# A change to a kernel

A Trainium2 kernel in Tile for eight cores. Each change is traced through the code before it is run; then its result is given, and at the end why.

## The inputs

From the reference program:

~~~python
D_MODEL = 2048
BATCH = 1
SEQ = 256
DEPTH = 1
D_FF = 5632
GLA_HEADS = 4
GLA_DK = 128
GLA_DV = 256
GLA_CHUNK = 64
GLA_GATE_RANK = 16
GLA_GATE_NORMALIZER = 16.0
MOBA_HEADS = 8
MOBA_HEAD_DIM = 128
MOBA_BLOCK = 256
MOBA_TOPK = 3
MOBA_QUERY_CHUNK = 16
ALIBI_MAX_BIAS = 8.0
NORM_EPS = 1e-6
GLA_QK_WIDTH = GLA_HEADS * GLA_DK
GLA_V_WIDTH = GLA_HEADS * GLA_DV
MOBA_WIDTH = MOBA_HEADS * MOBA_HEAD_DIM
MIX_WIDTH = GLA_V_WIDTH + MOBA_WIDTH
IN_SIZES = (GLA_QK_WIDTH, GLA_QK_WIDTH, GLA_V_WIDTH, GLA_V_WIDTH, GLA_GATE_RANK, MOBA_WIDTH, MOBA_WIDTH, MOBA_WIDTH)
IN_WIDTH = 2 * GLA_QK_WIDTH + 2 * GLA_V_WIDTH + GLA_GATE_RANK + 3 * MOBA_WIDTH
kernel_name = "hybrid_gla_moba_macaron_layer"
_drawn_inputs = setup_float32
def setup_float32(seed: int = 0) -> dict:
    key = jax.random.key(0)
    ks = jax.random.split(key, 18)
    L = DEPTH
    def normal(k, shape, fan_in):
        return jax.random.normal(k, shape, jnp.float32) * (fan_in ** -0.5)
    def gain(k, shape):
        return 1.0 + 0.05 * jax.random.normal(k, shape, jnp.float32)
    return {
        "x": jax.random.normal(ks[0], (BATCH, SEQ, D_MODEL), jnp.float32),
        "ffn1_pre_norm": gain(ks[1], (L, D_MODEL)),
        "ffn1_w_gate": normal(ks[2], (L, D_MODEL, D_FF), D_MODEL),
        "ffn1_w_up": normal(ks[3], (L, D_MODEL, D_FF), D_MODEL),
        "ffn1_w_down": normal(ks[4], (L, D_FF, D_MODEL), D_FF),
        "ffn1_post_norm": gain(ks[5], (L, D_MODEL)),
        "mix_pre_norm": gain(ks[6], (L, D_MODEL)),
        "w_in": normal(ks[7], (L, D_MODEL, IN_WIDTH), D_MODEL),
        "gla_w_decay_up": normal(ks[8], (L, GLA_GATE_RANK, GLA_QK_WIDTH), GLA_GATE_RANK),
        "gla_b_decay": 0.05 * jax.random.normal(ks[9], (L, GLA_QK_WIDTH), jnp.float32),
        "gla_out_norm": gain(ks[10], (L, GLA_DV)),
        "w_out": normal(ks[11], (L, MIX_WIDTH, D_MODEL), MIX_WIDTH),
        "mix_post_norm": gain(ks[12], (L, D_MODEL)),
        "ffn2_pre_norm": gain(ks[13], (L, D_MODEL)),
        "ffn2_w_gate": normal(ks[14], (L, D_MODEL, D_FF), D_MODEL),
        "ffn2_w_up": normal(ks[15], (L, D_MODEL, D_FF), D_MODEL),
        "ffn2_w_down": normal(ks[16], (L, D_FF, D_MODEL), D_FF),
        "ffn2_post_norm": gain(ks[17], (L, D_MODEL)),
    }
def setup_float32(seed=0):
    import zlib
    import numpy as np
    out = dict(_drawn_inputs(seed))
    spreads = {}
    factors = {'gla_b_decay': 4.357, 'ffn2_post_norm': 3.577}
    for name, (base, spread) in spreads.items():
        noise = np.random.default_rng([zlib.crc32(name.encode()), seed]).standard_normal(out[name].shape)
        drawn = base * np.exp(spread * noise) if base else spread * noise
        out[name] = jnp.asarray(drawn.astype(out[name].dtype))
    for name, factor in factors.items():
        out[name] = (out[name] * factor).astype(out[name].dtype)
    return out
def setup_inputs():
    return {k: jnp.asarray(v).astype(jnp.bfloat16) for k, v in setup_float32(0).items()}
~~~

## The kernel

This version passes the check below. Parts that the changes do not touch are left out, as marked.

~~~python
import contextlib
from collections import deque
import ml_dtypes
import numpy as np
import concourse.bass as bass
from concourse import mybir
from concourse.libnrt import PhysicalAddress
from concourse.replica_groups import get_dma_mask_from_physical, logical_to_physical_core_id
C8 = ("core_a", "core_b", "hbm")
BF = mybir.dt.bfloat16
F32 = mybir.dt.float32
AF = mybir.ActivationFunctionType
ALU = mybir.AluOpType
AX = mybir.AxisListType
GROUPS = [list(range(8))]
D = 2048
LAND = {}
FF = 704
EPS = 1e-6
def input_shard_spec():
    return {
        "ffn1_w_gate": (None, None, C8),
        "ffn1_w_up": (None, None, C8),
        "ffn1_w_down": (None, C8, None),
        "ffn2_w_gate": (None, None, C8),
        "ffn2_w_up": (None, None, C8),
        "ffn2_w_down": (None, C8, None),
        "gla_w_decay_up": (None, None, ("core_a", "core_b")),
        "gla_b_decay": (None, ("core_a", "core_b")),
        "gla_out_norm": (None, "hbm"),
    }
# ... lines 32 to 56 left out
def kernel(tc, ins, outs):
# ... lines 58 to 66 left out
    with contextlib.ExitStack() as es:
        nc.scalar.preload_act_table_set("natural_log_exp_and_others")
        cp = es.enter_context(tc.sbuf_pool(name="const", bufs=1))
        wp = es.enter_context(tc.sbuf_pool(name="weights", bufs=1))
        sp = es.enter_context(tc.sbuf_pool(name="acts", bufs=1))
        tp = es.enter_context(tc.sbuf_pool(name="tmp", bufs=2))
        pgu = es.enter_context(tc.psum_pool(name="pgu", bufs=2))
        pdn = es.enter_context(tc.psum_pool(name="pdn", bufs=4))
        psm = es.enter_context(tc.psum_pool(name="psm", bufs=2))
        xsb = sp.tile([128, 2, D], BF, name="xsb")
        xin = ins["x"][0].rearrange("(h p) d -> p h d", p=128)
        nc.sync.dma_start(out=xsb[:, 0, :], in_=xin[:, 0, :])
        small = cp.tile([128, 144], BF, name="small")
# ... lines 80 to 82 left out
        norms_bf = cp.tile([128, 6, 16], BF, name="norms_bf")
        NORMS = ["ffn1_pre_norm", "ffn1_post_norm", "mix_pre_norm", "mix_post_norm", "ffn2_pre_norm", "ffn2_post_norm"]
        nc.sync.dma_start(out=norms_bf[:, 0, :], in_=ins[NORMS[0]][0].rearrange("(p k) -> p k", p=128))
        nc.sync.dma_start(out=xsb[:, 1, :], in_=xin[:, 1, :])
        fcon = cp.tile([128, f32_np.shape[1]], F32, name="fcon")
        DA = fcon[:, 0:128]
        DB = fcon[:, 128:384]
        UT = fcon[:, 384:512]
        CM = fcon[:, 512:640]
        TM = fcon[:, 640:768]
        ccon = cp.tile([128, 16], F32, name="ccon")
# ... lines 94 to 100 left out
        def blocker(us):
            total, n = us + sum(u for u, _, _ in sent), 0
            while n < len(sent) and total > 3.7:
                total -= sent[n][0]
                n += 1
            return n
        def place(us, ent, mine, dep=None):
            item = [ent, us, mine, 0.0, ent, dep]
            queue.append(item)
            rest = list(queue)
            if not mine:
                rest.remove(item)
                k = len(rest)
                while k and rest[k - 1][4] > ent:
                    k -= 1
                rest.insert(k, item)
                queue[:] = rest
            t = 30.84
            for it in queue:
                it[4] = it[0] if it[5] is None else max(it[0], it[5][3] + 1.75)
                t = it[3] = max(t, it[4]) + it[1]
            dma_t[0] = t
            return item
        def landed(i):
            return [it for it in queue if it[2]][i][3]
        sent = deque()
        def start(us, out, in_, now):
            if now:
                nc.sync.dma_start(out=out, in_=in_)
            else:
                pending.append((us, out, in_))
        def flush(n):
            for _ in range(n):
                us, out, in_ = pending.popleft()
                popped[0] += 1
                nc.sync.dma_start(out=out, in_=in_)
                place(us, 0.0, True)
        def after(inst, other, why):
            tc.add_manual_dep(
                inst.ins,
                other.ins.name,
                mybir.DependencyInfo(mybir.DependencyClass.Sync, mybir.DependencyReason.DATA),
                reason=why,
            )
        def pop():
            us, out, in_ = pending.popleft()
            popped[0] += 1
            d = nc.sync.dma_start(out=out, in_=in_)
            after(d, last[0], "pace")
            if fence[0] is not None:
                after(d, fence[0], "yield to exchange")
            dep = None
            if us > 0.3:
                for _ in range(blocker(us)):
                    dep = sent.popleft()
                if dep is not None:
                    after(d, dep[1], "queue")
            item = place(us, clock[0] + 1.2, True, dep and dep[2])
            if us > 0.3:
                sent.append((us, d, item))
        windows = []
        cur = [0.0]
        def window(at, n):
            windows.append((cur[0] + at, n))
        def pump():
            while pending:
                us = pending[0][0]
                begin = max(dma_t[0], clock[0] + 1.2)
                if us > 0.3:
                    n = blocker(us)
                    if n:
                        begin = max(begin, sent[n - 1][2][3] + 1.75)
                for a, n in sorted(windows):
                    if begin >= a + 0.3:
                        begin = max(begin, a + n)
                    elif begin + us > a - 0.2:
                        return
                if begin > clock[0] + 2.2:
                    return
                pop()
                windows[:] = [w for w in windows if w[0] + w[1] > clock[0]]
        def need(left):
            while len(pending) > left:
                pop()
        def need_block(name):
            while popped[0] < blocks[name]:
                pop()
            return landed(blocks[name] - 1) + 0.5
        def await_block(name):
            for _ in range(40):
                if popped[0] >= blocks[name]:
                    break
                yield ("at", cur[0] + 0.4)
                yield ("none", 0.0)
            yield ("at", need_block(name))
        def need_win(more=0):
            while pending and popped[0] < tail + more:
                pop()
        gnb = cp.tile([128, 128], BF, name="gnb")
        wdb = cp.tile([32, 128], BF, name="wdb")
        wtok_bf = cp.tile([128, 3, 256], BF, name="wtok_bf")
        xtok = cp.tile([128, 2, 256], BF, name="xtok")
# ... lines 203 to 223 left out
        def load_ffn(pre, now):
# ... lines 225 to 227 left out
            tx = wp.tile([128, 16, 768], BF, name="tx")
            ty = wp.tile([128, 16, 640], BF, name="ty")
# ... lines 230 to 238 left out
            for c in range(5):
                w = wp.tile([128, D], BF, name=f"wd{c}")
                r0 = c * 128 + (64 if c >= 2 else 0)
                start(1.6, w[:], wd[r0 : r0 + 128, :], now)
                wds.append(w)
            w = wp.tile([128, 1024], BF, name="wd5")
            for b in range(2):
                half = wd[256:320, :].rearrange("r (a b c) -> r a b c", a=2, b=2)[:, :, b, :]
                start(0.4, w[b * 64 : b * 64 + 64, :].rearrange("r (a c) -> r a c", a=2), half, now)
            wds.append(w)
            return tx, ty, wds
        W1 = load_ffn("ffn1", True)
        w_in = ins["w_in"][0]
        WMV, WGL, WF1, WGV, WF2, WGG = 0, 128, 144, 272, 528, 784
        win = wp.tile([128, 16, 912], BF, name="win")
        wo = wp.tile([128, 2, D], BF, name="wo")
        hd = pid // 2
        SLOPE = ccon[:, 0:1]
        PSC = ccon[:, 1:2]
        par = pid % 2
        blocks = {}
        def load_win(us, name, dst, off, n, step, small=()):
            small = list(small)
            for a in range(0, 16, step):
                src = w_in[:, off : off + n] if isinstance(off, int) else w_in[:, bass.ds(off, n)]
                src = src.rearrange("(p k) n -> p k n", p=128)[:, a : a + step, :]
                start(us, win[:, a : a + step, dst : dst + n], src, False)
                if small:
                    tiny(small.pop(0))
            blocks[name] = len(pending)
        def tiny(i):
            us, o, v = consts[i]
            start(us, o, v, False)
# ... lines 272 to 287 left out
        onesf = cp.tile([128, 128], F32, name="onesf")
        nc.gpsimd.memset(onesf[:], 1.0)
        epst = cp.tile([128, 1], F32, name="epst")
        nc.gpsimd.memset(epst[:], EPS)
        lnh = cp.tile([128, 1], F32, name="lnh")
        nc.gpsimd.memset(lnh[:], float(np.log(0.5)))
        def rsqrt(out, in_, n, mul=1.0):
            nc.scalar.activation(out, in_, AF.Ln, bias=epst[:], scale=1.0 / n)
            nc.scalar.activation(out, out, AF.Exp, scale=-0.5, bias=0.0 if mul == 1.0 else lnh[:])
        nw = cp.tile([128, 6, 16], F32, name="nw")
        nc.scalar.copy(nw[:, 0, :], norms_bf[:, 0, :])
        def nwb(i):
            return nw[:, i, :].unsqueeze(2).to_broadcast([128, 16, 16])
        class PE:
            @staticmethod
            def matmul(*a, **kw):
                last[0] = nc.tensor.matmul(*a, **kw)
            @staticmethod
            def transpose(*a, **kw):
                last[0] = nc.tensor.transpose(*a, **kw)
# ... lines 308 to 311 left out
        GAP = {"none": 0.0, "pe": 0.0, "dve": 0.07, "act": 0.07, "pool": 0.05}
        class Stream:
            def __init__(self, prio, gen, at):
                self.prio, self.gen, self.end, self.eng, self.key, self.slot = prio, gen, at, None, None, None
                self.step()
            def step(self):
                while True:
                    try:
                        req = next(self.gen)
                    except StopIteration:
                        streams.remove(self)
                        return
                    if isinstance(req, dict):
                        self.req = req
                        return
                    kind, val = req
                    if kind == "at":
                        self.end, self.eng = max(self.end, val), None
                        cur[0] = self.end
                    elif kind == "until":
                        self.key, self.req = val, None
                        return
                    elif kind == "take":
                        self.slot, self.req = val, None
                        return
                    else:
                        self.req = {kind: val}
                        return
            def when(self):
                t = 0.0
                for e in self.req:
                    r = self.end
                    if self.eng is not None:
                        r += GAP[e] if e == self.eng else (0.2 if self.eng == "pe" else 0.13)
                    t = max(t, r, eng[e])
                return t
        def spawn(prio, gen):
            streams.append(None)
            st = Stream.__new__(Stream)
            streams[-1] = st
            st.__init__(prio, gen, cur[0])
        slots = {"sm": [0.0, 0.0]}
        def give(kind):
            slots[kind].append(cur[0])
        def run():
            while streams:
                best = None
                for st in sorted(streams, key=lambda q: q.prio):
                    if st.slot is not None:
                        if not slots[st.slot]:
                            continue
                        at = slots[st.slot].pop(0)
                        if at > st.end:
                            st.end, st.eng = at, None
                        st.slot = None
                        cur[0] = st.end
                        st.step()
                        best = False
                        break
                    if st.key is not None:
                        if st.key not in done:
                            continue
                        st.end, st.eng, st.key = max(st.end, done[st.key]), None, None
                        cur[0] = st.end
                        st.step()
                        best = False
                        break
                    k = (st.when(), st.prio)
                    if best is None or k < best[0]:
                        best = (k, st)
                if best is False:
                    continue
                t0, st = best[0][0], best[1]
                clock[0] = max(clock[0], t0)
                pump()
                longest = 0.0
                for e, c in st.req.items():
                    if e == "pe":
                        tick = int(t0 / 3.413)
                        cols[tick] = cols.get(tick, 0.0) + c * 1950.0
                        if cols.get(tick - 1, 0.0) < 3060.0:
                            c *= 1.625
                    eng[e] = t0 + c
                    longest = max(longest, c)
                st.eng = next(iter(st.req)) if len(st.req) == 1 else "dve"
                st.end = t0 + longest
                cur[0] = st.end
                st.step()
        def arrival(name, us):
            at = max(cur[0] + 0.5, LAND.get(name, 0.0) - 0.75 - us)
            for w in sorted(windows):
                if w[0] + w[1] > at - 1.0:
                    windows.remove(w)
                    break
            return place(us, at, False)[3] + 0.75 + (1.0 if name[-1] == "1" else 0.2)
        xT = sp.tile([128, 16, 256], BF, name="xT")
        selq = cp.tile([128, 8, 128], BF, name="selq")
        nc.gpsimd.memset(selq[:], 0.0)
        for j in range(8):
            nc.gpsimd.tensor_copy(selq[:, j, j::8], sel)
        htok = [xtok[:, h, :] for h in range(2)]
        hres = [sp.tile([128, 16, 16], F32, name=f"hres{h}") for h in range(2)]
        rbc1 = sp.tile([128, 256], F32, name="rbc1")
        rcol1 = [sp.tile([128, 1], F32, name=f"rcol1_{h}") for h in range(2)]
        def evac_x(pt, h, g):
            c = h * 128
            if (h, g) in ((0, 1), (1, 1), (1, 3)):
                yield ("act", 1.1)
                for k in range(4):
                    nc.scalar.mul(xT[:, g * 4 + k, c : c + 128], pt[:, k, :], nw[:, 0, g * 4 + k : g * 4 + k + 1])
                nc.scalar.copy(hres[h][:, g * 4 : g * 4 + 4, :], pt[:, :, bass.ds(spid * 16, 16)])
# ... lines 423 to 431 left out
        def startup():
            ssqs = []
            yield ("at", 3.9)
            for h in range(2):
                for g in range(4):
                    yield ("pe", 0.27)
                    if h == 0 or g >= 2:
                        pt = pdn.tile([128, 4, 128], BF, name="dn")
                    else:
                        pt = psm.tile([128, 4, 128], BF, name="sm")
# ... lines 442 to 444 left out
                    if h == 1 and g == 0:
                        yield ("at", 5.7)
                    if h == 1 and g >= 1:
                        yield ("at", 7.3 + 0.7 * (g - 1))
            done["xT"] = 8.2
            yield ("at", 8.9)
            for h in range(2):
                yield ("act", 1.9)
                ssq = tp.tile([128, 1], F32, name="xssq")
                junk = tp.tile([128, D], BF, name="src")
                nc.scalar.activation(junk[:], xsb[:, h, :], AF.Square, accum_out=ssq[:])
                ssqs.append(ssq)
            dgs = []
            for h in range(2):
                yield ("dve", 0.2)
                dg = tp.tile([128, 128], F32, name="dg")
                nc.vector.tensor_scalar(dg[:], idb, ssqs[h][:], None, op0=ALU.mult)
                dgs.append(dg)
            yield ("pe", 0.44)
            pbs = []
            for h in range(2):
                pb = psm.tile([128, 128], F32, name="sm")
                PE.matmul(pb[:], lhsT=onesf[:], rhs=dgs[h][:], start=True, stop=True)
                pbs.append(pb)
            yield ("act", 0.95)
            for h in range(2):
                rsqrt(rbc1[:, h * 128 : h * 128 + 128], pbs[h][:], D)
            done["rbc1"] = cur[0]
            yield ("act", 0.6)
            for h in range(2):
                rsqrt(rcol1[h][:], ssqs[h][:], D)
            yield ("at", 34.0)
            yield ("act", 0.6)
            yield from await_block("norms")
            for i, sc in enumerate([1.0, 0.5, 1.0, 1.0, 1.0, 0.5]):
                if i:
                    nc.scalar.mul(nw[:, i, :], norms_bf[:, i, :], sc)
            yield ("at", 46.0)
            yield from await_block("gg")
            yield ("act", 0.2)
            nc.scalar.copy(gnw[:], gnb[:])
        def gu_weight(W, b, which, k):
            tx, ty, _ = W
            if b == 5:
                return tx[:, k, 256:384]
            if b < 2:
                return (tx if which == 0 else ty)[:, k, b * 128 : b * 128 + 128]
            if which == 0:
                return ty[:, k, b * 128 : b * 128 + 128]
            return tx[:, k, 128 + b * 128 : 256 + b * 128]
        class Both:
            def __init__(self, *parts):
                self.parts = parts
            def __getitem__(self, at):
                rows, which, cols = at
                return self.parts[which][rows, cols]
        nev = [0]
        layer = [1]
        ngu = [2]
        def gu_evac(p, b, n, rbc, aT, col, key=None, slot=None):
# ... lines 505 to 510 left out
            if n0 >= 2:
                yield ("until", f"ev{n0 - 2}")
            if key:
                yield ("until", key)
            big = 1.0 if n == 256 else 0.65
            yield ("dve", 0.34 * big)
            t1 = tp.tile([128, n], F32, name="t1")
            nc.vector.tensor_tensor(t1[0:m, :], g, rbc()[0:m, :], op=ALU.mult)
            yield ("dve", 0.36 * big)
            gm = tp.tile([128, n], F32, name="gm")
            nc.vector.tensor_tensor(gm[0:m, :], t1[0:m, :], u, op=ALU.mult)
            if slot is not None:
                done[f"gu{slot}"] = cur[0]
            yield ("act", 0.3 * big)
            e = tp.tile([128, n], F32, name="e")
# ... lines 526 to 532 left out
            if b == 5:
                nc.vector.tensor_tensor(aT[64:128, b, col : col + n], gm[0:m, :], e[0:m, :], op=ALU.mult)
            done[f"ev{n0}"] = cur[0]
            for cc in range(col, col + n, 128):
                done[f"aT{layer[0]}_{cc}_{b}"] = cur[0]
        def gu_block(W, b, rhs, n, rbc, aT, col, key=None):
            p = None
# ... lines 540 to 543 left out
            for which in range(2 if b < 5 else 1):
                for k0 in range(0, 16, 4):
                    yield ("pe", 4 * n / 1950.0)
                    if p is None:
                        p = pgu.tile([128, 2, n], F32, name="gu")
                    for k in range(k0, k0 + 4):
                        PE.matmul(p[:, which, :], lhsT=gu_weight(W, b, which, k), rhs=rhs(k), start=k == 0, stop=k == 15)
            spawn(2, gu_evac(p, b, n, rbc, aT, col, key, slot))
        def down_evac(src, ps, j, rcol, key):
            yield ({"dve": 0.66, "act": 0.57})
            c = j * 1024
            nc.vector.tensor_scalar(src[:, c : c + 512], ps[2 * j][:], rcol[:], None, op0=ALU.mult)
            fence[0] = nc.scalar.activation(src[:, c + 512 : c + 1024], ps[2 * j + 1][:], AF.Copy, scale=rcol[:])
            done[f"{key}_{j}"] = cur[0]
        def down(W, aT, col, rcol, src, key, early=0, land=None):
            wds = W[2]
            ps = {}
            def mm(c, i):
                if i not in ps:
                    ps[i] = pdn.tile([128, 512], F32, name="dn")
                PE.matmul(
                    ps[i][:], lhsT=aT[:, c, col : col + 128], rhs=wds[c][:, i * 512 : i * 512 + 512], start=c == 0, stop=False
                )
            for c in range(early):
                yield ("until", f"aT{layer[0]}_{col}_{c}")
                if land:
                    yield ("at", land(c))
                yield ("pe", 1.05)
                for i in range(4):
                    mm(c, i)
            for j in range(2):
                for c in range(early, 5):
                    yield ("until", f"aT{layer[0]}_{col}_{c}")
                    if land:
                        yield ("at", land(c))
                    yield ("pe", 0.53)
                    mm(c, 2 * j)
                    mm(c, 2 * j + 1)
                    if j == 1 and c == early:
                        window((5 - early) * 0.53 + 1.5, 1.5)
                yield ("until", f"aT{layer[0]}_{col}_5")
                if land:
                    yield ("at", land(4) + 0.8)
                yield ("pe", 0.37)
                for i in (2 * j, 2 * j + 1):
                    r0 = 64 * (i % 2)
                    PE.matmul(
                        ps[i][:],
                        lhsT=aT[r0 : r0 + 64, 5, col : col + 128],
                        rhs=wds[5][r0 : r0 + 64, j * 512 : j * 512 + 512],
                        start=False,
                        stop=True,
                    )
                spawn(1, down_evac(src, ps, j, rcol, key))
        nex = [0]
        rvs = [sp.tile([128, D], BF, name=f"rv{h}") for h in range(2)]
        def exchange_rs(src, h, stage, lo, hi):
            nex[0] += 1
            rv = xsb[:, h, lo:hi] if stage == 1 else rvs[h][:, lo:hi]
            with tc.collective(replica_groups=GROUPS, shared_outs=[rv], sems=1, stream=f"rs{nex[0]}") as cc:
                inc = cc.remote_dma_broadcast_einops(
                    rv, src[:, lo:hi], remote_sem=cc.sems[0], rearrange="R (S a) c -> S (R a) c"
                )
                cc.wait_inc(cc.sems[0], inc, acquire=[rv])
            return xsb[:, h, :] if stage == 1 else rvs[h][:]
        agt = [sp.tile([128, 1152], F32, name=f"ag_h{h}") for h in range(2)]
        def exchange_ag(pay, n, h, stage):
            nex[0] += 1
            late = xT[:].rearrange("p k t -> p (k t)").bitcast(F32)
            buf = {(0, 0): agt[0][:], (0, 1): agt[1][:], (1, 0): late, (1, 1): agt[0][:], (2, 0): agt[1][:], (2, 1): late}
            ag = buf[stage, h][:, 0 : 8 * n].rearrange("p (r c) -> p r c", r=8)
            with tc.collective(replica_groups=GROUPS, shared_outs=[ag], sems=1, stream=f"ag{nex[0]}") as cc:
                inc = cc.remote_dma_broadcast_einops(ag, pay, remote_sem=cc.sems[0], repeat="R p c -> S p R c")
                cc.wait_inc(cc.sems[0], inc, acquire=[ag])
            return ag
        def colsum(dst, sq):
            return nc.vector.tensor_reduce(dst, sq.rearrange("p k a -> p a k"), axis=AX.X, op=ALU.add)
        def token_norm(rv, h, i, out, ats=(0.0, 0.0)):
            pr = None
            if ats[0] > 0.0 and h == 1:
                pr = pdn.tile([128, 256], F32, name="dn")
                spawn(30, keep_warm(pr[:], lambda: cur[0] > ats[0] - 0.1))
            for j0 in (0, 4):
                yield ("at", ats[j0 // 4])
                yield ("pe", 0.53)
                if pr is None:
                    pr = pdn.tile([128, 256], F32, name="dn")
                for j in range(j0, j0 + 4):
                    PE.matmul(pr[:], lhsT=selq[:, j, :], rhs=rv[:, j * 256 : j * 256 + 256], start=j == 0, stop=j == 7)
            yield ("act", 0.36)
            sq = tp.tile([128, 256], BF, name="sqt")
            cs = tp.tile([128, 1], F32, name="cst")
            nc.scalar.activation(sq[:], pr[:], AF.Square, accum_out=cs[:])
            yield ("pe", 0.15)
            pn = pdn.tile([128, 1], F32, name="dn")
            PE.matmul(pn[:], lhsT=TM, rhs=cs[:], start=True, stop=True)
            yield ("dve", 0.34)
            fw = tp.tile([128, 256], F32, name="fwt", bufs=1)
            nc.vector.tensor_tensor(fw[:], pr[:], wtok_bf[:, i, :], op=ALU.mult)
            yield ("act", 0.4)
            r = tp.tile([128, 1], F32, name="rt")
            rsqrt(r[:], pn[:], D, 1.0 if i == 1 else 0.5)
            yield ("dve", 0.4)
            nc.vector.scalar_tensor_tensor(out, fw[:], r[:], htok[h], op0=ALU.mult, op1=ALU.add)
        def keep_tokens(rv, h, i):
            yield ("until", ("aT2_0_2", "aT2_0_5")[h] if i else ("op0", "op1")[h])
            if i or h:
                need_win()
            else:
                yield from await_block("gg")
            ht = sp.tile([128, 256], F32, name=f"htok{h}", bufs=2)
            if i:
                yield ("until", f"tok{h}_{i - 1}")
            yield from token_norm(rv, h, i, ht[:])
            htok[h] = ht[:]
            done[f"tok{h}_{i}"] = cur[0]
        def reduce_norm(src, h, ipost, ipre, key, res, ready):
            stage = ipost // 2
            split = stage == 2 and h == 1
            ats = []
            for i in range(2):
                yield ("until", f"{ready}_{i}")
# ... lines 666 to 668 left out
                rv = exchange_rs(src, h, stage, i * 1024 if split else 0, i * 1024 + 1024)
                ats.append(arrival(f"rs{stage}_{i}_{h}", 0.73 if split else 1.46))
            ats = [ats[0], ats[-1]]
            if ipre is None:
                pay = tp.tile([128, 128], F32, name="payf")
                yield ("until", f"tok{h}_1")
                yield from token_norm(rv, h, 2, pay[:].bitcast(BF), ats)
                yield ("pool", 0.1)
                res[h] = exchange_ag(pay[:], 128, h, 2)
                done[key] = arrival(f"ag2_{h}", 1.46)
                return
            hr = hres[h]
            pr = None
            for i in range(2):
                yield ("at", ats[i])
                if i == 0:
                    yield ("take", "sm")
                yield ("pe", 0.46)
                if pr is None:
                    prn = psm.tile([128, 17, 16], F32, name="sm")
                    pr, pn = prn[:, 0:16, :], prn[:, 16, :]
                for k in range(8 * i, 8 * i + 8):
                    PE.matmul(pr[:, k, :], lhsT=rv[:, k::16], rhs=sel, start=True, stop=True)
            window(4.9, 1.8)
            yield ("act", 0.26)
            sq = tp.tile([128, 16, 16], F32, name="sq")
            nc.scalar.activation(sq[:], pr, AF.Square)
            yield ("dve", 0.34)
            cs = tp.tile([128, 16], F32, name="cs")
            colsum(cs[:], sq[:])
            yield ("pe", 0.15)
            PE.matmul(pn, lhsT=onesf[:], rhs=cs[:], start=True, stop=True)
            yield ({"act": 0.3, "dve": 0.34})
            fw = tp.tile([128, 16, 16], F32, name="fw")
            nc.vector.tensor_tensor(fw[:], pr, nwb(ipost), op=ALU.mult)
            r = tp.tile([128, 16], F32, name="r")
            rsqrt(r[:], pn, D)
            give("sm")
            yield ("dve", 0.34)
            nc.vector.tensor_tensor(fw[:], fw[:], r[:].unsqueeze(1).to_broadcast([128, 16, 16]), op=ALU.mult)
            yield ("dve", 0.34)
            nc.vector.tensor_tensor(hr[:], fw[:], hr[:], op=ALU.add)
            yield ({"act": 0.31, "dve": 0.34})
            pay = tp.tile([128, 16, 9], F32, name="pay")
            pv = pay[:].rearrange("p a k -> p (a k)")
            pb = pv.bitcast(BF).rearrange("p (a k) -> p k a", k=18)
            sq2 = tp.tile([128, 16, 16], F32, name="sq")
# ... lines 716 to 719 left out
            yield ("pool", 0.1)
            res[h] = exchange_ag(pv, 144, h, ipost // 2)
            done[key] = arrival(f"ag{ipost // 2}_{h}", 1.64)
            spawn(9, keep_tokens(rv, h, ipost // 2))
        def stats(ag, box, key):
            yield ("dve", 0.14)
            sst = tp.tile([128, 128], F32, name="sst")
            nc.vector.tensor_copy(sst[:], ag.rearrange("p r c -> p (r c)")[:, 8::9])
            yield ("take", "sm")
            yield ("pe", 0.4)
            pp = psm.tile([128, 129], F32, name="sm")
# ... lines 731 to 734 left out
            rcol = tp.tile([128, 1], F32, name="rcol")
# ... lines 736 to 738 left out
            rbc = tp.tile([128, 128], F32, name="rbc")
            rsqrt(rbc[:], p1, D)
            give("sm")
            box["rbc"] = rbc
            done[key] = cur[0]
            done["rbc_" + key[-1]] = cur[0]
        def ag_rhs(ag):
            v = ag.rearrange("p r c -> p (r c)").bitcast(BF)
            return lambda k: v[:, k::18]
        aT = sp.tile([128, 6, 256], BF, name="aT")
# ... lines 749 to 751 left out
        def ffn1():
            yield ("until", "xT")
            ps = []
            for which in range(2):
                order = ((0, 0, 8), (1, 0, 8), (0, 8, 16), (1, 8, 16))
                for b, k0, k1 in order:
                    if which == 1:
                        yield ("at", 10.7 if k0 == 0 else 12.25)
                    yield ("pe", (k1 - k0) * 0.131)
                    if not ps:
                        ps = [pgu.tile([128, 2, 256], F32, name="gu") for _ in range(2)]
# ... lines 763 to 773 left out
            for a in range(4):
                for which in range(2):
                    yield ("at", 13.45 + 2.58 * a + 1.4 * which)
                    for b in range(2, 5):
                        yield ("pe", 0.265)
                        if (b, which) not in acc:
                            if which == 0 or b == 2:
                                acc[b, which] = pdn.tile([128, 128], F32, name="dn")
                            else:
                                acc[b, which] = psm.tile([128, 128], F32, name="sm")
# ... lines 784 to 795 left out
            src = tp.tile([128, D], BF, name="src")
            yield from down(W1, aT, 0, rcol1[0], src, "d1_0", early=4, land=lambda c: 24.2 + 1.59 * c)
            spawn(1, reduce_norm(src, 0, 1, 2, "ag1_0", ag1, "d1_0"))
            done["downA"] = cur[0]
        def ffn1b():
            for b in range(2, 6):
                yield from gu_block(W1, b, lambda k: xT[:, k, 128:256], 128, lambda: rbc1[:, 128:256], aT, 128)
            yield ("until", "downA")
            src = tp.tile([128, D], BF, name="src")
            yield from down(W1, aT, 128, rcol1[1], src, "d1_1")
            spawn(2, reduce_norm(src, 1, 1, 2, "ag1_1", ag1, "d1_1"))
            W2[0] = load_ffn("ffn2", False)
        glrT = sp.tile([32, 2, 128], BF, name="glrT")
        nc.gpsimd.memset(glrT[:], 1.0)
        ATm = sp.tile([128, 3, 128], BF, name="ATm")
        nc.gpsimd.memset(ATm[:], 0.0)
        gnw = cp.tile([128, 128], F32, name="gnw")
        gv = [sp.tile([128, 256], BF, name=f"gv{h}") for h in range(2)]
        mv = [sp.tile([128, 128], BF, name=f"mv{h}") for h in range(2)]
        mkT = sp.tile([128, 256], BF, name="mkT")
        kxA = sp.tile([128, 128], BF, name="kxA")
        oTs = [sp.tile([128, 2, 128], BF, name=f"oT{h}") for h in range(2)]
        vpar = vpid % 2
        W2 = [None]
        def pair_exchange(h, which, snd, n, dt=BF):
            rcv = sp.tile([128, n], dt, name=f"rcv{which}{h}")
# ... lines 822 to 836 left out
        def pr(x, h):
            return x if h == 0 else 11.5 + x / 10.0
        def mixer(h):
            yield ("until", f"ag1_{h}")
            ag = ag1[h]
            rhs = ag_rhs(ag)
            box = {}
            spawn(pr(1, h), stats(ag, box, f"st1_{h}"))
            yield from await_block("norms")
            def fm(t, m, off, name):
                yield from await_block(name)
                for k0 in range(0, 16, 4):
                    yield ("pe", 4 * 128 / 1950.0)
                    for k in range(k0, k0 + 4):
                        PE.matmul(t, lhsT=win[:, k, off : off + m], rhs=rhs(k), start=k == 0, stop=k == 15)
            def tm(n, off, name):
                yield from await_block(name)
                for k0 in range(0, 16, 4):
                    yield ("pe", 4 * n / 1950.0)
                    if k0 == 0:
                        tiles[off] = pdn.tile([128, n], F32, name="dn")
                    for k in range(k0, k0 + 4):
                        PE.matmul(
                            tiles[off][:], lhsT=rhs(k), rhs=win[:, k, off : off + n], start=k == 0, stop=k == 15
                        )
            tiles = {}
            gt = {}
            p = pgu.tile([16, 128], F32, name="gu")
            yield from fm(p[:], 16, WGL, "gl")
            spawn(pr(3, h), gla(h, p, box, gt))
            p1 = pgu.tile([128, 128], F32, name="gu")
            yield from fm(p1[:], 128, WF1, "f1")
            p2 = pgu.tile([128, 2, 128], F32, name="gu")
# ... lines 870 to 878 left out
            spawn(pr(4, h), evac_tm(box, tiles[WMV], mv[h], f"mv{h}"))
            p0 = pdn.tile([128, 512], F32, name="dn")
            if h == 0:
                spawn(30, keep_warm(p0[:, 0:256], lambda: "moba0" in done and "gla0" in done))
            yield ("until", f"moba{h}")
            yield ("until", f"gla{h}")
            yield from await_block("wo")
            oT = oTs[h]
            src = tp.tile([128, D], BF, name="src")
            for j in range(4):
                yield ("pe", 0.53)
                p = pdn.tile([128, 512], F32, name="dn") if j else p0
                for i in (1, 0):
                    PE.matmul(
                        p[:], lhsT=oT[:, i, :], rhs=wo[:, i, j * 512 : j * 512 + 512], start=i == 1, stop=i == 0
                    )
                if j == 0:
                    window(1.6 + 1.7, 1.5)
                spawn(1, out_evac(src, p, j, f"op{h}"))
            spawn(1 + h, reduce_norm(src, h, 3, 4, f"ag2_{h}", ag2, f"op{h}"))
        def pair_in(h, box, p1, p2, gt):
            ysb = tp.tile([128, 2, 2, 128], BF, name="ysb")
            snd = tp.tile([128, 2, 128], BF, name="snd")
            yield ("until", f"rbc_{h}")
            rbc = box["rbc"]
            yield ("dve", 0.26)
            nc.vector.scalar_tensor_tensor(snd[:, 0, :], p1[:], PSC, rbc[:], op0=ALU.mult, op1=ALU.mult)
            yield ("dve", 0.26)
            fence[0] = nc.vector.scalar_tensor_tensor(
                snd[:, 1, :], p2[:, bass.ds(1 - vpar, 1), :], PSC, rbc[:], op0=ALU.mult, op1=ALU.mult
            )
            yield ("pool", 0.3)
            rcv = pair_exchange(h, "a", snd[:].rearrange("p a b -> p (a b)"), 256)
            got = arrival(f"pa{h}", 0.15)
            yield ("dve", 0.36)
            nc.vector.scalar_tensor_tensor(
                ysb[:, bass.ds(vpar, 1), 1, :], p2[:, bass.ds(vpar, 1), :], PSC, rbc[:], op0=ALU.mult, op1=ALU.mult
            )
            nc.vector.tensor_copy(ysb[:, bass.ds(vpar, 1), 0, :], snd[:, 0, :])
            yield ("at", got)
            yield ("dve", 0.14)
            nc.vector.tensor_copy(ysb[:, bass.ds(1 - vpar, 1), :, :].rearrange("p o a b -> p (o a b)"), rcv[:])
            gt["qs"], gt["ks"] = ysb[:, 0, 0, :], ysb[:, 1, 0, :]
            gt["mq"], gt["mk"] = ysb[:, 0, 1, :], ysb[:, 1, 1, :]
            done[f"qk{h}"] = cur[0]
        def evac_tm(box, p, out, key):
            yield ("until", "rbc_" + key[-1])
            yield ("dve", 0.26)
            nc.vector.tensor_scalar(out[:], p[:], box["rcol"][:], None, op0=ALU.mult)
            done[key] = cur[0]
        def gate(h, box, p, gt):
            gg = tp.tile([128, 128], F32, name="gg")
# ... lines 931 to 933 left out
            ge = tp.tile([128, 128], F32, name="ge")
# ... lines 935 to 938 left out
            gw = tp.tile([128, 128], F32, name="gw")
# ... lines 940 to 944 left out
            gt["gw"] = gw
            done[f"gw{h}"] = cur[0]
        def keep_warm(p, over):
            for _ in range(40):
                yield ("pe", 0.14)
                if over():
                    return
                PE.matmul(p, lhsT=idb, rhs=selq[:, 0:2, :], start=True, stop=True)
        def out_evac(src, p, j, key):
            if j % 2 == 0:
                yield ("dve", 0.62)
                nc.vector.tensor_copy(src[:, j * 512 : j * 512 + 512], p[:])
            else:
                yield ("act", 0.5)
                fence[0] = nc.scalar.copy(src[:, j * 512 : j * 512 + 512], p[:])
            if j % 2 == 1:
                done[f"{key}_{j // 2}"] = cur[0]
            if j == 3:
                done[key] = cur[0]
        def gla(h, pgl, box, gt):
            yield ("until", f"rbc_{h}")
            yield ("dve", 0.2)
            nc.vector.tensor_tensor(glrT[0:16, h, :], pgl[:], box["rbc"][0:16, :], op=ALU.mult)
            yield ("take", "sm")
            yield ("pe", 0.1)
            pz = psm.tile([128, 128], F32, name="sm")
            PE.matmul(pz[:], lhsT=glrT[0:17, h, :], rhs=wdb[0:17, :], start=True, stop=True)
            yield ("act", 0.16)
            az = tp.tile([128, 128], F32, name="az", bufs=1)
# ... lines 974 to 979 left out
            la = tp.tile([128, 128], F32, name="la", bufs=1)
            nc.vector.scalar_tensor_tensor(la[:], pz[:], 0.0, az[:], op0=ALU.min, op1=ALU.subtract)
            give("sm")
            yield ("take", "sm")
            yield ("pe", 0.26)
            pG = psm.tile([128, 128], F32, name="sm")
            PE.matmul(pG[:], lhsT=la[:], rhs=UT, start=True, stop=True)
            yield ("dve", 0.28)
            G = tp.tile([128, 128], F32, name="G", bufs=1)
            nc.vector.tensor_copy(G[:], pG[:])
            give("sm")
            nG = tp.tile([128, 2], F32, name="nG")
            nc.vector.tensor_scalar(nG[:], G[:, 31:128:64], -1.0, None, op0=ALU.mult)
            eq = tp.tile([128, 128], F32, name="eq")
            ek = tp.tile([128, 192], F32, name="ek", bufs=1)
            ex = tp.tile([128, 128], F32, name="ex", bufs=1)
# ... lines 996 to 1008 left out
            qe = tp.tile([128, 128], BF, name="qe", bufs=1)
            nc.vector.tensor_tensor(qe[:], qs, eq[:], op=ALU.mult)
            yield ("dve", 0.36)
            kd = tp.tile([128, 192], BF, name="kd", bufs=1)
            nc.vector.tensor_tensor(kd[:, 0:64], ks[:, 0:64], ek[:, 0:64], op=ALU.mult)
            nc.vector.tensor_tensor(kd[:, 64:192], ks, ek[:, 64:192], op=ALU.mult)
            yield ("take", "sm")
            yield ("pe", 0.2)
            pA = psm.tile([128, 128], F32, name="sm")
# ... lines 1018 to 1021 left out
            nc.vector.tensor_tensor(ATm[:, h, 64:128], pA[:, 64:128], CM[:, 64:128], op=ALU.mult)
            give("sm")
            if h == 1:
                yield ("dve", 0.2)
                qx = tp.tile([128, 128], BF, name="qx", bufs=1)
                nc.vector.tensor_tensor(qx[:], qs, ex[:], op=ALU.mult)
                yield ("take", "sm")
                yield ("pe", 0.1)
                pX = psm.tile([128, 128], F32, name="sm")
                PE.matmul(pX[:], lhsT=kxA[:], rhs=qx[:], start=True, stop=True)
                yield ("act", 0.16)
                nc.scalar.copy(ATm[:, 2, :], pX[:])
                give("sm")
            yield ("until", f"gv{h}")
            yield ("take", "sm")
            yield ("pe", 0.15 * (h + 1))
            po = psm.tile([128, 256], F32, name="sm")
# ... lines 1039 to 1044 left out
            osq = tp.tile([128, 256], BF, name="osq", bufs=1)
            oss = tp.tile([128, 1], F32, name="oss")
            nc.scalar.activation(osq[:], po[:], AF.Square, accum_out=oss[:])
            yield ("act", 0.42)
            rr = tp.tile([128, 1], F32, name="rr")
            rsqrt(rr[:], oss[:], 256)
            yield ("dve", 0.2)
            orr = tp.tile([128, 128], F32, name="orr", bufs=1)
            nc.vector.tensor_scalar(
                orr[:], po[:].rearrange("p (a b) -> p a b", a=2)[:, bass.ds(vpar, 1), :], rr[:], None, op0=ALU.mult
            )
            give("sm")
            yield ("until", f"gw{h}")
            yield ("dve", 0.2)
            og = tp.tile([128, 128], BF, name="og")
            nc.vector.tensor_tensor(og[:], orr[:], gt["gw"][:], op=ALU.mult)
            yield ("take", "sm")
            yield ("pe", 0.1)
            poT = psm.tile([128, 128], BF, name="sm")
            PE.transpose(poT[:], og[:], idb)
            yield ("dve", 0.13)
            nc.vector.tensor_copy(oTs[h][:, 0, :], poT[:])
            give("sm")
            done[f"gla{h}"] = cur[0] + 0.1
            if h == 0:
                yield ("act", 0.29)
# ... lines 1071 to 1073 left out
        def moba(h, box, gt):
# ... lines 1075 to 1080 left out
            pS = pdn.tile([128, 256], F32, name="dn")
            PE.matmul(pS[:, 0:ns], lhsT=mq, rhs=mkT[:, 0:ns], start=True, stop=True)
            yield ("dve", 0.26 + 0.14 * h)
            L = tp.tile([128, 256], F32, name="L", bufs=1)
# ... lines 1085 to 1088 left out
            nmx = tp.tile([128, 1], F32, name="nmx")
            nc.vector.tensor_reduce(nmx[:], L[:, 0:ns], axis=AX.X, op=ALU.max, negate=True)
            yield ("act", 0.39 + 0.1 * h)
            Pf = tp.tile([128, 256], F32, name="P", bufs=1)
            psu = tp.tile([128, 1], F32, name="psu")
            nc.scalar.activation(Pf[:, 0:ns], L[:, 0:ns], AF.Exp, bias=nmx[:], accum_out=psu[:])
            yield ("dve", 0.08)
            rsu = tp.tile([128, 1], F32, name="rsu")
            nc.vector.reciprocal(rsu[:], psu[:])
            yield ("dve", 0.2 + 0.06 * h)
            Pb = tp.tile([128, 256], BF, name="Pb")
            nc.vector.tensor_scalar(Pb[:, 0:ns], Pf[:, 0:ns], rsu[:], None, op0=ALU.mult)
            yield ("pe", 0.1 * (h + 1))
            pPT = pdn.tile([128, 2, 128], BF, name="dn")
# ... lines 1103 to 1105 left out
            PT = tp.tile([128, 2, 128], BF, name="PT")
# ... lines 1107 to 1109 left out
            pom = pdn.tile([128, 128], F32, name="dn")
# ... lines 1111 to 1113 left out
            nc.scalar.copy(oTs[h][:, 1, :], pom[:])
            done[f"moba{h}"] = cur[0] + 0.1
        aT2 = sp.tile([128, 6, 256], BF, name="aT")
        def ffn2(h):
            yield ("until", f"ag2_{h}")
            layer[0] = 2
            if h == 0:
                need(0)
            ag = ag2[h]
            box = {}
            spawn(1, stats(ag, box, f"st2_{h}"))
            for b in range(6):
                yield from gu_block(W2[0], b, ag_rhs(ag), 128, lambda: box["rbc"][:], aT2, h * 128, f"st2_{h}")
            src = tp.tile([128, D], BF, name="src")
            yield from down(W2[0], aT2, h * 128, box["rcol"], src, f"d2_{h}")
# ... lines 1129 to 1141 left out
        ENG = mybir.EngineType
# ... lines 1143 to 1145 left out
~~~

## The check

Each version is built for the chip and then run in the instruction-level simulator with its race detector on. The run must end, and the outputs must be finite and agree with the reference within bounds. A version can fail by a data race, a semaphore race, a deadlock, NaN or inf, wrong values, a read of memory that it has not written, or a refusal by the build. The simulator fills memory that was never written with NaN and refuses most reads of bytes that still belong to an earlier tile. Tile gives a tile its slot at its first write; tiles of one tag take their slots in the order in which the code first writes them, while other ready work may be reordered; a deadlock over slots is found when the kernel is built. The race detector takes semaphore waits and drains, with what follows from them, as order. Queue order serves between TensorE's matmuls and transposes, except in the row-tile case below; on another engine it does not order a compute instruction's write after an earlier compute instruction's read, whatever the distance. It also counts as data races, when nothing orders them, two engines on one PSUM bank and 32-partition quadrant, reads included; two matmuls from different row tiles of one tiling mode into one bank and quadrant; and two Pool instructions in which different Q7 cores both read or both write the same 16 partitions, the cores being counted from each operand's start partition. A wait on an engine's compute instruction covers its earlier compute instructions. Most reads of SBUF or PSUM bytes last written under another tensor's name are refused, padding included.

## Change 1, to the kernel above

~~~diff
--- before.py
+++ after.py
@@ -160,8 +160,8 @@
                 sent.append((us, d, item))
         windows = []
         cur = [0.0]
-        def window(at, n):
-            windows.append((cur[0] + at, n))
+        def window(tag, at, n):
+            windows.append((cur[0] + at, n, tag))
         def pump():
             while pending:
                 us = pending[0][0]
@@ -170,7 +170,7 @@
                     n = blocker(us)
                     if n:
                         begin = max(begin, sent[n - 1][2][3] + 1.75)
-                for a, n in sorted(windows):
+                for a, n, _ in sorted(windows):
                     if begin >= a + 0.3:
                         begin = max(begin, a + n)
                     elif begin + us > a - 0.2:
@@ -350,7 +350,7 @@
             st = Stream.__new__(Stream)
             streams[-1] = st
             st.__init__(prio, gen, cur[0])
-        slots = {"sm": [0.0, 0.0]}
+        slots = {"sm": [0.0, 0.0], "tok": [0.0, 0.0]}
         def give(kind):
             slots[kind].append(cur[0])
         def run():
@@ -399,10 +399,7 @@
                 st.step()
         def arrival(name, us):
             at = max(cur[0] + 0.5, LAND.get(name, 0.0) - 0.75 - us)
-            for w in sorted(windows):
-                if w[0] + w[1] > at - 1.0:
-                    windows.remove(w)
-                    break
+            windows[:] = [w for w in windows if w[2] != name[:3] + name[-1]]
             return place(us, at, False)[3] + 0.75 + (1.0 if name[-1] == "1" else 0.2)
         xT = sp.tile([128, 16, 256], BF, name="xT")
         selq = cp.tile([128, 8, 128], BF, name="selq")
@@ -580,7 +577,7 @@
                     mm(c, 2 * j)
                     mm(c, 2 * j + 1)
                     if j == 1 and c == early:
-                        window((5 - early) * 0.53 + 1.5, 1.5)
+                        window(f"rs{2 * int(key[1]) - 2}{key[-1]}", (5 - early) * 0.53 + 1.5, 1.5)
                 yield ("until", f"aT{layer[0]}_{col}_5")
                 if land:
                     yield ("at", land(4) + 0.8)
@@ -619,6 +616,7 @@
         def colsum(dst, sq):
             return nc.vector.tensor_reduce(dst, sq.rearrange("p k a -> p a k"), axis=AX.X, op=ALU.add)
         def token_norm(rv, h, i, out, ats=(0.0, 0.0)):
+            yield ("take", "tok")
             pr = None
             if ats[0] > 0.0 and h == 1:
                 pr = pdn.tile([128, 256], F32, name="dn")
@@ -638,13 +636,14 @@
             pn = pdn.tile([128, 1], F32, name="dn")
             PE.matmul(pn[:], lhsT=TM, rhs=cs[:], start=True, stop=True)
             yield ("dve", 0.34)
-            fw = tp.tile([128, 256], F32, name="fwt", bufs=1)
+            fw = tp.tile([128, 256], F32, name="fwt", bufs=2)
             nc.vector.tensor_tensor(fw[:], pr[:], wtok_bf[:, i, :], op=ALU.mult)
             yield ("act", 0.4)
             r = tp.tile([128, 1], F32, name="rt")
             rsqrt(r[:], pn[:], D, 1.0 if i == 1 else 0.5)
             yield ("dve", 0.4)
             nc.vector.scalar_tensor_tensor(out, fw[:], r[:], htok[h], op0=ALU.mult, op1=ALU.add)
+            give("tok")
         def keep_tokens(rv, h, i):
             yield ("until", ("aT2_0_2", "aT2_0_5")[h] if i else ("op0", "op1")[h])
             if i or h:
@@ -689,7 +688,7 @@
                     pr, pn = prn[:, 0:16, :], prn[:, 16, :]
                 for k in range(8 * i, 8 * i + 8):
                     PE.matmul(pr[:, k, :], lhsT=rv[:, k::16], rhs=sel, start=True, stop=True)
-            window(4.9, 1.8)
+            window(f"ag{ipost // 2}{h}", 4.9, 1.8)
             yield ("act", 0.26)
             sq = tp.tile([128, 16, 16], F32, name="sq")
             nc.scalar.activation(sq[:], pr, AF.Square)
@@ -893,7 +892,7 @@
                         p[:], lhsT=oT[:, i, :], rhs=wo[:, i, j * 512 : j * 512 + 512], start=i == 1, stop=i == 0
                     )
                 if j == 0:
-                    window(1.6 + 1.7, 1.5)
+                    window(f"rs1{h}", 1.6 + 1.7, 1.5)
                 spawn(1, out_evac(src, p, j, f"op{h}"))
             spawn(1 + h, reduce_norm(src, h, 3, 4, f"ag2_{h}", ag2, f"op{h}"))
         def pair_in(h, box, p1, p2, gt):
~~~

### Trace

**Step 1. The hunks.**
- `window(tag, at, n)` appends `(cur[0] + at, n, tag)`; a host-side list with no memory.
- `pump` unpacks `a, n, _`.
- `slots` gains `"tok": [0.0, 0.0]`, a host-side count.
- `arrival` drops every window whose tag equals `name[:3] + name[-1]`, instead of the first late one.
- `down`, `reduce_norm` and `mixer` pass tags to `window`.
- `token_norm` begins with `("take", "tok")` and ends with `give("tok")`; this touches the order of its `dn` banks and of its `sqt`, `cst`, `fwt`, `rt` tiles.
- `fwt` goes from one slot of [128, 256] F32 to two.

**Step 2. Tuples and tags.** Does any reader still expect pairs? `pump` sorts triples and unpacks three; its pruning line uses `w[0]` and `w[1]` only. `arrival` reads `w[2]`. Ties in the sort compare strings, which is legal.

For `down` with key `"d1_0"`, `key[1]` is `"1"`, so the tag is `rs` + 0 + `0` = `rs00`. The arrival `rs0_1_0` gives `"rs0" + "0"`, equal. For `"d2_1"` the tag is `rs21`, and `rs2_1_1` gives `rs21`. The mixer's `rs10` meets `rs1_1_0`. `ag{ipost // 2}{h}` with ipost 1, h 1 is `ag01`, meeting `ag0_1`. `pa0` forms `pa00`, which no window carries, so it now removes nothing.

All printed callers pass three arguments. Nothing here can raise.

**Step 3. What a different set of windows does.** A window only decides when `pump` calls `pop`. Could a late pop let a read be emitted before its load? The mixer's weights pass through `await_block`, which after at most 40 rounds calls `need_block`, and that pops until `popped[0]` reaches the block. `ffn2` at h 0 calls `need(0)`. `keep_tokens` calls `need_win()` or awaits `gg`. These gates count pops and do not look at windows.

Could an early pop make a cycle? `pop` adds waits on `last[0]`, `fence[0]` and an entry of `sent`, all already emitted. The second load of `tx`, `ty` and `wd*` reuses the first set's slots, but `W2[0] = load_ffn("ffn2", False)` follows both `down` calls on `W1`, so those reads are emitted already. The bodies of `load_ffn` and some loads are left out; the printed callers fix the order. An old window left in the list just gives `begin = max(begin, a + n)`. Only timing moves.

**Step 4. The scheduler's take.** Can `run` be left with no runnable stream, so that `best[0][0]` is taken from None? `step` sets `self.slot = "tok"`; `run` pops a value from `slots["tok"]` or skips the stream.

Takers for one h come in series: `keep_tokens(…, 0)` sets `tok{h}_0`; `keep_tokens(…, 1)` yields `("until", f"tok{h}_{i - 1}")` first; the final one yields `("until", f"tok{h}_1")`. So there is at most one holder per h, two in all, against two entries.

First trip: `tok` is [0, 0]; h 0 pops one, h 1 may pop the other. Each gives back after its last instruction, so the stage 1 trips find an entry, and so do the stage 2 trips. Between take and give `token_norm` yields only `at`, `pe`, `act` and `dve`; no `until` is held over a slot. The take never starves.

**Step 5. The warm-up matmuls into `pr`.** For h 1 with `ats[0] > 0`, `keep_warm` writes `pr` with `start=True`. Could the later start put one of these after the real group has begun? `pr` is made only after the take. `keep_warm` returns once `cur[0] > ats[0] - 0.1`, and `cur[0]` is the end of its 0.14 request, so an emitted one began no later than about `ats[0] - 0.24`. The real group is requested at `ats[0]` or later, and `run` picks the smallest time. A late take makes the first test true and no warm matmul is emitted. The real first matmul also has `start=j == 0`, which the Trainium skill says clears the written-bits of the bank and quadrants and overwrites. Sums stay right.

**Step 6. PSUM slots.** `dn` has four banks. Each `token_norm` holds `pr` while it asks for `pn`; two of them hold two banks. `down` in `ffn2` finishes a pair of tiles without needing another before `down_evac`, so it gives banks back. The concurrency was already two by step 4, so the take adds no holder. `early=4`, which fills all four banks, occurs only in `ffn1`, before any token norm. The unseen lines of `moba` and `mixer` are unaltered by this. No new circular hold is seen.

**Step 7. `fwt` with two slots.** Writer: `tensor_tensor(fw[:], pr[:], wtok_bf…)` on VectorE, one PSUM input and one SBUF input, unchanged. Reader: the closing `scalar_tensor_tensor`. First trip takes slot 0, second slot 1; a third begins after a give, so its slot's reader is emitted earlier, and Tile supplies the wait for it. Each trip writes all 256 columns first, so no stale bytes are read. `sqt`, `cst` and `rt` already had two.

**Step 8. A late read of `rvs`.** Stage 2 overwrites `rvs[h]`, which the stage 0 token norm reads. Does the take push that read past the exchange? By step 4 it does not block; an entry's time is at most the time of an earlier give. The stage 0 norm follows `op{h}`, and the stage 2 exchange follows that half's second feed-forward, for h 1 at least up to the first pair of tiles of its `down`. No inversion is shown.

**Step 9. Space.** Growth is 1024 bytes per partition. From the printed tiles:
- Weights: 24576 + 20480 + 20480 + 2048 + 29184 + 8192 = 104960.
- Acts: about 49728, with `aT` and `aT2` in one slot and `rcv` counted for `"a"`.
- Const: `fcon` at 768 columns, about 10208.
- Tmp after the change: about 44160.

The sum is 209056. The Trainium skill gives about 208 KiB usable, leaving about 3700. The estimate is tight, and `pair_exchange` and others are partly left out, so unseen tiles could alter it; on printed lines it fits.

**Step 10. Weighing.** No race, cycle, stale read or value change follows from the lines. The riskiest new access is the second `fwt` slot, for its 1 KiB and its reuse; reuse is closed by `give("tok")` after the last reader, and space by the sum in step 9. The remaining doubt is a build refusal for space. The forecast is a pass.

Verdict before the run: it passes the check (chance of passing: 86 in 100).

### Result

The version passed the check.

## Why change 1 passed

A near version deadlocked:

~~~text
concourse.bass_interp.DeadlockException: Deadlock detected!
Tile fwt_2163 (needed by I-2164, InstTensorTensor from kernel.py::639) is waiting for a slot of tag 'fwt' (without tag= or offset=, a tile's tag is its name) of pool 'tmp' (bufs=1); all of that tag's slots are held by fwt_2145.
Tile gu_2252 (needed by I-2253, InstMatmult from kernel.py::304) is waiting for a slot of tag 'gu' (without tag= or offset=, a tile's tag is its name) of pool 'pgu' (bufs=2); all of that tag's slots are held by gu_2147, gu_2210.
If the tiles on a line above must be live at the same time, raise bufs= for their tag or give some of them another tag.
[cut]
~~~

From that version to this one:

~~~diff
--- before.py
+++ after.py
@@ -351,5 +351,5 @@
             streams[-1] = st
             st.__init__(prio, gen, cur[0])
-        slots = {"sm": [0.0, 0.0]}
+        slots = {"sm": [0.0, 0.0], "tok": [0.0, 0.0]}
         def give(kind):
             slots[kind].append(cur[0])
@@ -617,4 +617,5 @@
             return nc.vector.tensor_reduce(dst, sq.rearrange("p k a -> p a k"), axis=AX.X, op=ALU.add)
         def token_norm(rv, h, i, out, ats=(0.0, 0.0)):
+            yield ("take", "tok")
             pr = None
             if ats[0] > 0.0 and h == 1:
@@ -636,5 +637,5 @@
             PE.matmul(pn[:], lhsT=TM, rhs=cs[:], start=True, stop=True)
             yield ("dve", 0.34)
-            fw = tp.tile([128, 256], F32, name="fwt", bufs=1)
+            fw = tp.tile([128, 256], F32, name="fwt", bufs=2)
             nc.vector.tensor_tensor(fw[:], pr[:], wtok_bf[:, i, :], op=ALU.mult)
             yield ("act", 0.4)
@@ -643,4 +644,5 @@
             yield ("dve", 0.4)
             nc.vector.scalar_tensor_tensor(out, fw[:], r[:], htok[h], op0=ALU.mult, op1=ALU.add)
+            give("tok")
         def keep_tokens(rv, h, i):
             yield ("until", ("aT2_0_2", "aT2_0_5")[h] if i else ("op0", "op1")[h])
~~~

The weak place is `fwt`, written by `tensor_tensor(fw[:], pr[:], …)` and last read by the closing `scalar_tensor_tensor`. Between the two, `token_norm` yields `("act", 0.4)` and `("dve", 0.4)`, so the other half's `token_norm` can emit its own `fwt` write first.

What keeps it right is `bufs=2`. Each half has at most one `token_norm` open, because `("until", f"tok{h}_{i - 1}")` and `("until", f"tok{h}_1")` put its trips in series. Two tiles can therefore overlap, never three. `("take", "tok")` with two entries states the same bound; by these untils the list is never empty when a stream takes from it, so the take can at most move that stream's start to the time of an earlier give.

The near version had `bufs=1` and no take. Its message names `fwt_2163` waiting for the only slot, held by `fwt_2145`, and a `gu` tile waiting for two held slots. Likely the second half's write came in code order before the first tile's closing reader; the message is cut, so the rest of the cycle is not shown.

The kernel before change 1 also has `bufs=1` and no take. Likely its schedule kept the two spans apart, since re-tagged windows move when loads are popped, and emission with them.

The rule comes from the check's statement on slots and from the message: tiles that must be live together need as many slots.

On a chip. No chip run of this version is shown, and a pass in the simulator leaves that open.

The trace in hindsight. The forecast was right. Steps 4 and 7 decided it: at most one `token_norm` per half, so two `fwt` tiles against two slots, every column written before it is read. The recount agrees: 104960 + 49728 + 10208 + 44160 = 209056 bytes, about 3700 under the usable space of about 208 KiB. The trace did not ask what `bufs=1` would have done with two overlapping halves, which is likely the fault behind the near version's message on `fwt`. The pass settles the space doubt of step 9 and the slot doubt of step 6 for this build. Steps 3, 6 and 9 leaned in part on left-out lines, and said so for steps 3, 6 and 9.

To carry over. When a change moves the emission order of interleaved streams, count for each tag with `bufs=1` how many streams can stand between its first write and last read, and compare that with the slots.
